# A change to a kernel

A Trainium2 kernel in raw Bass. Each change is traced through the code before it is run; then its result is given, and at the end why.

## The inputs

From the reference program:

~~~python
D_MODEL = 1024
BATCH = 1
SEQ = 512
DEPTH = 2
DEC_BATCH = 8
DEC_SEQ = 8
PAST_LEN = 1024
PAGE_SIZE = 128
HEAD_DIM = 64
SWA_WIDTH = D_MODEL // 2
N_Q_HEADS = SWA_WIDTH // HEAD_DIM
N_KV_HEADS = 2
Q_PER_KV = N_Q_HEADS // N_KV_HEADS
KV_WIDTH = N_KV_HEADS * HEAD_DIM
WINDOW = 128
ROPE_THETA = 500000.0
ROT_DIM = HEAD_DIM // 4
POOL_WINDOWS = (2, 4, 8, 16)
N_POOL_GROUPS = 4
POOL_WIDTH = D_MODEL // 4
POOL_GROUP = POOL_WIDTH // N_POOL_GROUPS
POOL_STATE = max(POOL_WINDOWS) - 1
N_MEM = 256
N_X_HEADS = 4
X_WIDTH = N_X_HEADS * HEAD_DIM
N_BRANCH = 3
IN_COLS = POOL_WIDTH + SWA_WIDTH + 2 * KV_WIDTH + X_WIDTH + N_BRANCH * D_MODEL
SPLITS = (POOL_WIDTH,
          POOL_WIDTH + SWA_WIDTH,
          POOL_WIDTH + SWA_WIDTH + KV_WIDTH,
          POOL_WIDTH + SWA_WIDTH + 2 * KV_WIDTH,
          POOL_WIDTH + SWA_WIDTH + 2 * KV_WIDTH + X_WIDTH)
D_FF = 256 * math.ceil(8 * D_MODEL / 3 / 256)
ALPHA = (2 * DEPTH) ** 0.25
BETA = (8 * DEPTH) ** -0.25
~~~

The reference program's inputs, by name, type and shape:

~~~text
x_prompt: float32 [1, 512, 1024]
x_sample: float32 [8, 8, 1024]
cache_swa_k: float32 [2, 8, 128, 2, 64]
cache_swa_v: float32 [2, 8, 128, 2, 64]
state_pool: float32 [2, 8, 15, 256]
cache_mem_k: float32 [2, 8, 256, 4, 64]
cache_mem_v: float32 [2, 8, 256, 4, 64]
mem_prompt: float32 [1, 256, 1024]
w_mem_k: float32 [2, 1024, 256]
w_mem_v: float32 [2, 1024, 256]
ffn1_w_gate: float32 [2, 1024, 2816]
ffn1_w_up: float32 [2, 1024, 2816]
ffn1_w_down: float32 [2, 2816, 1024]
ln1_g: float32 [2, 1024]
ln1_b: float32 [2, 1024]
w_in: float32 [2, 1024, 4352]
pool_mix: float32 [2, 4, 64, 64]
pool_scale: float32 [2, 256]
attn_sink: float32 [2, 8]
w_br_pool: float32 [2, 256, 1024]
w_br_swa: float32 [2, 512, 1024]
w_br_cross: float32 [2, 256, 1024]
w_o: float32 [2, 1024, 1024]
ln2_g: float32 [2, 1024]
ln2_b: float32 [2, 1024]
ffn2_w_gate: float32 [2, 1024, 2816]
ffn2_w_up: float32 [2, 1024, 2816]
ffn2_w_down: float32 [2, 2816, 1024]
ln3_g: float32 [2, 1024]
ln3_b: float32 [2, 1024]
~~~

## The kernel

This version passes the check below. Parts that the changes do not touch are left out, as marked.

~~~python
from contextlib import ExitStack
import concourse.bass as bass
from concourse import mybir
F32 = mybir.dt.float32
F32R = mybir.dt.float32r
ALU = mybir.AluOpType
ACT = mybir.ActivationFunctionType
AX = mybir.AxisListType
L = 2
P = 128
D = 1024
KC = D // P
KP = KC // 2
T_PROMPT = 512
DEC_B, DEC_T = 8, 8
T = T_PROMPT + DEC_B * DEC_T
# ... lines 17 to 20 left out
WIN = 128
N_MEM = 256
# ... lines 23 to 83 left out
H_FORM = {"P1": 0, "P5": 1, "P2": 2, "P6": 3, "P3": 4, "P7": 5, "P4": 6}
H_GROUPS = [[(0, 2), (2, 7)] for _ in range(FC // 2)]
H_GROUPS[9], H_GROUPS[10] = [(0, 2), (2, 4)], [(0, 2), (2, 3), (3, 4)]
PARTED = (6, 12, 18)
def h_place(j, h):
    return (2 * (j % 2) + h) if j // 2 in LAST else ((0, 7), (2, 4))[j % 2][h]
GROUPS = [("swa_sample",), ("cross_sample",)]
for _n in range(N_BLK):
    GROUPS += [("swa", _n, 0), ("swa", _n, 1), ("cross", _n)]
NG = len(GROUPS)
S_ORDER = ["var0", "q2"]
T_ORDER = ["mean0", "q3", "v"]
# ... lines 96 to 102 stand in the diff
T_ORDER += [("merge", m) for m in range(KC)] + ["mean1", "mean2"]
S_USE = {k: i for i, k in enumerate(S_ORDER)}
T_USE = {k: i for i, k in enumerate(T_ORDER)}
NS, NT = len(S_ORDER), len(T_ORDER)
C_COS, C_SIN, C_ID, C_ONES = 0, T, 2 * T, 2 * T + P
C_MASK = 2 * T + 2 * P
C_MSC = C_MASK + 2 * P
C_MSN = C_MSC + P
C_INVW = C_MSN + 4 * 64
C_TAB = C_INVW + 2
NCST = C_TAB + 32
P_LN, P_MIX, P_SCALE, P_SINK, P_SROW = 0, 48, 48 + 256, 48 + 256 + 2, 48 + 256 + 10
# ... lines 115 to 117 left out
TMP = XP_P + DEC_B * XP_S
def build(nc, wblk, wg, wd, wt_d, x0, mem0, cst_d, par_d, mks_d, mvs_d, kcs_d, vcs_d, sps_d,
          y_out, kT_out, v_out, poolp_out, pools_out, mk_out, mv_out, kc_out, vc_out):
    with ExitStack() as ctx:
        def sb(name, shape, dt=F32):
            return ctx.enter_context(nc.sbuf_tensor(name, [P] + shape, dt))
        def sem(name):
            return ctx.enter_context(nc.semaphore(name))
# ... lines 126 to 130 left out
        xps_t = sb("xps", [2 * DEC_B * XP_S])
        XT, WA, WB, HT, SCR = 4 * 7 * 4 * TH * 2, 24576, 28672, 3 * 7 * 4 * TH * 2, 14 * 4 * TH
        sizes = (XT, WA, WB, HT, SCR)
        base = (nc.sbuf_base + 31) // 32 * 32
        region = ctx.enter_context(nc.sbuf_tensor("region", [P, sum(sizes) // 4], F32))
        assert nc.sbuf_base == base + sum(sizes), (nc.sbuf_base, base)
        o_xt, o_wa, o_wb, o_ht, o_scr = (sum(sizes[:i]) for i in range(5))
        def at(name, off, shape, dt=F32):
            return nc.alloc_sbuf_tensor_at(name, [P] + shape, dt, offset=base + off)
        xth, xtl = at("xth", o_xt, [KP, 7, TH], F32R), at("xtl", o_xt + XT // 2, [KP, 7, TH], F32R)
        xh, xl = at("xh", o_xt, [KC, T], F32R), at("xl", o_xt + KC * T * 4, [KC, T], F32R)
        GB = o_xt + 2 * KC * T * 4
        gates = at("gates", GB, [N_GATE_EARLY * T])
        CB = GB + T * 4
# ... lines 145 to 150 stand in the diff
        rawB = at("rawB", o_wb + 12288, [2048])
        fraw = [rawA, rawB]
        raw = rawA[:, :].rearrange("p (s n) -> p s n", s=2)
        wh = hiA[:, :].rearrange("p (s n) -> p s n", s=2)
        wl = loA[:, :].rearrange("p (s n) -> p s n", s=2)
        yh, yl = at("yh", o_wb, [KC, T], F32R), at("yl", o_wb + KC * T * 4, [KC, T], F32R)
        x_tail = [at("xh_tail", o_xt + 3 * TH * 4, [512], F32R), at("xl_tail", o_xt + XT // 2 + 3 * TH * 4, [512], F32R)]
        x_head = [[at(f"{n}_head{f}", o_ht + (0 if f else 16384) + 2048 * i, [512], F32R)
                   for i, n in enumerate(("wh", "wl"))] for f in range(2)]
        xbh, xbl = at("xbh", o_ht + HT - KP * TH * 4, [KP, TH], F32R), at("xbl", o_wb + 20480, [KP, TH], F32R)
        hth, htl = at("hth", o_ht, [3, 7, TH], F32R), at("htl", o_ht + HT // 2, [3, 7, TH], F32R)
        MB = o_ht + 8192
        assert o_wb + 2 * KC * T * 4 == MB
        mgh, mgl = at("mgh", MB, [KC * T], F32R), at("mgl", MB + KC * T * 4, [KC * T], F32R)
        memh, meml = at("memh", o_ht, [KC, N_MEM], F32R), at("meml", o_ht + 8192, [KC, N_MEM], F32R)
        mwh = at("mwh", o_scr, [2, 1024], F32R)
        mwl = at("mwl", o_ht + 32768, [2, 1024], F32R)
        raw_mem = rawB[:, :].rearrange("p (s n) -> p s n", s=2)
        qwh, qwl = at("qwh", o_ht + 16000, [2, 1024], F32R), at("qwl", o_ht + 40192, [2, 1024], F32R)
        assert 11 * TH * 4 <= 16000 and 16000 + 8192 <= HT // 2 and HT // 2 + 11 * TH * 4 <= 40192 and 40192 + 8192 <= HT
        owh, owl = at("owh", o_xt + 3 * TH * 4, [2, 7 * TH], F32R), at("owl", o_xt + XT // 2 + 3 * TH * 4, [2, 7 * TH], F32R)
        assert 4 * TH >= 1024
        mem = at("mem", o_ht + 16384, [KC, N_MEM])
        mtmp = at("mtmp", o_ht + 24576, [L, 4 * N_MEM])
        off = MB
        parts = {}
        for name, n in (("q", 4 * T), ("k", T), ("v", 5 * P), ("xq", 2 * T), ("xpp", 2 * XP_P),
                        ("prob0", 4 * 256), ("prob1", 4 * 256), ("pt", 2 * 512), ("qbd", DEC_B * 64),
                        ("xbd", 2 * DEC_B * 32)):
            parts[name] = at(name, off, [n])
# ... lines 181 to 187 left out
        xps = xps_t[:, :].rearrange("p (c b t) -> p c b t", c=2, b=DEC_B)
        pt = parts["pt"]
        prob = [parts["prob0"], parts["prob1"]]
        swapped = [parts["prob1"][:, 0:T], parts["pt"][:, 0:T]]
        qbd = parts["qbd"][:, :].rearrange("p (b r) -> p b r", b=DEC_B)
        xbd = parts["xbd"][:, :].rearrange("p (c b r) -> p c b r", c=2, b=DEC_B)
        hf = at("hf", o_scr, [8, TH])
        u2, u3, c11, c12, c22 = (at(n, o_scr + (8 + i) * TH * 4, [TH])
                                 for i, n in enumerate(("u2", "u3", "c11", "c12", "c22")))
        tf = at("tf", o_ht + 32768, [2, 4, TH])
        assert 32768 + 2 * 4 * TH * 4 <= HT - KP * TH * 4
        lnsum = at("lnsum", o_scr + 12 * TH * 4, [T])
        tmp = at("tmp", o_scr, [4, TMP])
        o_mem = o_scr + (4 * TMP * 4 + 31) // 32 * 32
        mk, mv = at("mk", o_mem, [2, N_MEM]), at("mv", o_mem + 2 * N_MEM * 4, [2, N_MEM])
        assert o_mem + 4 * N_MEM * 4 <= o_scr + SCR
        pair = [ctx.enter_context(nc.psum_tensor(f"pair{i}", [P, 2, 512], F32)) for i in range(2)]
        S = ctx.enter_context(nc.psum_tensor("S", [P, 2, 512], F32))
        TP = ctx.enter_context(nc.psum_tensor("TP", [P, 2, 512], F32))
# ... lines 207 to 209 left out
        fa, fs3, fs1 = S[:, 1, :], TP[:, 0, :], TP[:, 1, :]
        ident = cst[:, C_ID:C_ID + P]
# ... lines 212 to 218 left out
        def out_bank(m, h):
            if m < 6:
                return pair[m % 2][:, h, 0:TH]
            return (S, TP)[m % 2][:, 1, 0:TH]
# ... lines 223 to 230 left out
        cst_in, x_in, par_in = sem("cst_in"), sem("x_in"), sem("par_in")
        mem_in = [sem(f"mem_in{i}") for i in range(4)]
        raw_in = [sem("raw_in0"), sem("raw_in1")]
        raw_mem_in = [sem("raw_mem_in0"), sem("raw_mem_in1")]
        fraw_in = [sem("fraw_in0"), sem("fraw_in1")]
        mem_out, memkv_in = sem("mem_out"), sem("memkv_in")
        caches_in, values_in, state_in = sem("caches_in"), sem("values_in"), sem("state_in")
        stored, final_out = sem("stored"), sem("final_out")
        w_hi, w_lo = sem("w_hi"), sem("w_lo")
        f_hi, f_lo, f_lo_p = sem("f_hi"), sem("f_lo"), sem("f_lo_p")
        f_a21, f_sum = sem("f_a21"), sem("f_sum")
        blk_done, f_done = sem("blk_done"), sem("f_done")
        ep_set, p1_copied = sem("ep_set"), sem("p1_copied")
        al_act, al_dve, al_free = sem("al_act"), sem("al_dve"), sem("al_free")
        de_read, de_free, ep_free = sem("de_read"), sem("de_free"), sem("ep_free")
        c11_silu, c12_silu = sem("c11_silu"), sem("c12_silu")
        h_ready, h_hi, h_lo = sem("h_ready"), sem("h_hi"), sem("h_lo")
        xf_hi, xf_lo, xf_full = sem("xf_hi"), sem("xf_lo"), sem("xf_full")
        xt_sums, xt_hi, xt_lo = sem("xt_sums"), sem("xt_hi"), sem("xt_lo")
        head_silu, head_out, tail_add = sem("head_silu"), sem("head_out"), sem("tail_add")
        pair_free = [sem("pair_free0"), sem("pair_free1")]
        s_free, t_free = sem("s_free"), sem("t_free")
        x_hi = sem("x_hi")
        x_lo, x_lo_p = sem("x_lo"), sem("x_lo_p")
        x_full = sem("x_full")
        mem_hi, mem_ready = sem("mem_hi"), sem("mem_ready")
        half_done, half_added = sem("half_done"), sem("half_added")
        sum_ready, chunk_sum, mean_done, cent = sem("sum_ready"), sem("chunk_sum"), sem("mean_done"), sem("cent")
        sq_ready, sq_sum, sq_used, std_ready, normed = sem("sq_ready"), sem("sq_sum"), sem("sq_used"), sem("std_ready"), sem("normed")
        rot_clear, rot_in, rope_done, v_done = sem("rot_clear"), [sem("rot_in0"), sem("rot_in1")], sem("rope_done"), sem("v_done")
# ... lines 261 to 266 stand in the diff
        block = ctx.enter_context(nc.Block())
        def pq(l, off):
            return l * PAIRS + (PAIR_MEM + off)
        def n_use(l, off):
            return l * PAIRS + (PAIR_MEM + off)
        def s_count(l, name):
            return l * NS + S_USE[name]
        def t_count(l, name):
            return l * NT + T_USE[name]
        def done(fb, *what):
            return fb * len(RUN) + RUN_AT[what]
        def filled(fb, *what):
            return fb * len(HIGH) + HIGH_AT[what]
# ... lines 280 to 340 left out
        def half(h):
            return slice(h * TH, (h + 1) * TH)
# ... lines 343 to 352 left out
        def score_view(t, kind):
# ... lines 354 to 357 left out
            if kind == "cross_sample":
# ... lines 359 to 363 left out
            return t[:, :].rearrange("p (a b k) -> p a b k", a=2, b=2)
        def out_parts(i):
            g = GROUPS[i]
            o = TP[:, 0, :]
            if g[0] in ("swa", "cross"):
                c0 = 2 + 2 * g[2] if g[0] == "swa" else 6
                return [(lambda y: y[:, c0:c0 + 2, g[1] * WIN:(g[1] + 1) * WIN],
                         o[:, 0:256].rearrange("p (c t) -> p c t", c=2))]
            if g[0] == "swa_sample":
                return [(lambda y, kv=kv, gg=gg: y[kv * HD:(kv + 1) * HD, 2 + gg, T_PROMPT:T].rearrange("p (b t) -> p b t", b=8),
                         o.rearrange("p (b kv g t) -> p b kv g t", b=8, kv=2, g=4)[kv * HD:(kv + 1) * HD, :, kv, gg, :])
                        for kv in range(2) for gg in range(4)]
# ... lines 376 to 381 stand in the diff
        def _(sp):
            def load_block(qq, s):
                b = qq * 2 + s
                dst, arrived, _ = raw_of(qq)
                if 2 <= qq < PAIR_MEM:
                    sp.wait_ge(w_lo, b - 3)
                elif qq >= PAIR_MEM:
                    sp.wait_ge(w_lo, b - 1)
                sp.dma_start(dst[:, s, :], wblk[b]).then_inc(arrived[s], 16)
            def load_pair(qq):
                for s in range(2):
                    load_block(qq, s)
            def swap_rows(l, i):
# ... lines 395 to 399 left out
                for a in (0, HD):
                    for to, of in ((a, a + 8), (a + 8, a)):
                        sp.dma_start(swapped[i % 2][to:to + 8, :], chunk_in(i)[of:of + 8, :]).then_inc(rot_in[i % 2], 16)
# ... lines 403 to 440 left out
            for l in range(L):
                sp.dma_start(mk_out[l], mtmp[:, l, 0:2 * N_MEM]).then_inc(mem_out, 16)
                sp.dma_start(mv_out[l], mtmp[:, l, 2 * N_MEM:]).then_inc(mem_out, 16)
            for l in range(L):
                for u in range(2, LOADS):
# ... lines 446 to 449 left out
                    if u == 8:
                        src = kcs_d[l].rearrange("p (b k) -> p b k", b=DEC_B)[:, :, DEC_T:WIN]
# ... lines 452 to 457 left out
                sp.dma_start(vcs[:, :, :].rearrange("p b k -> p (b k)"), vcs_d[l]).then_inc(caches_in, 16)
                sp.dma_start(mcs[:, :, :].rearrange("p c k -> p (c k)"), mks_d[l]).then_inc(caches_in, 16)
# ... lines 460 to 474 left out
                sp.wait_ge(scores_done, l * NG + 2)
                sp.dma_start(mcs[:, :, :].rearrange("p c k -> p (c k)"), mvs_d[l]).then_inc(values_in, 16)
# ... lines 477 to 480 left out
                sp.wait_ge(t_free, t_count(l, "v") + 2)
# ... lines 482 to 503 left out
        def _(act):
# ... lines 505 to 507 left out
            act.sem_inc(t_free, 1)
            def round_w(qq, s):
# ... lines 510 to 517 left out
                nc.scalar.activation(split_of(qq)[0][:, s, 0:1024], src[:, s, :], ACT.Copy).then_inc(w_hi, 1)
            def fill(fb, u, prod):
# ... lines 520 to 528 left out
                nc.scalar.activation(slot((hiA, hiB), prod, n), src, ACT.Copy).then_inc(f_hi, 1)
            def fill_head(fb, g, q):
# ... lines 531 to 547 left out
                nc.scalar.activation(head_slot(f, 0, g, q), src, ACT.Copy).then_inc(f_hi, 1)
            def fill_tail(fb, p):
# ... lines 550 to 553 left out
                nc.scalar.activation(tail_slot(fb % 2, 0, p), fraw[p // 4][:, (p % 4) * 512:(p % 4) * 512 + 512],
                                     ACT.Copy).then_inc(f_hi, 1)
            def fill_a21(fb, u):
# ... lines 557 to 560 left out
                nc.scalar.activation(fa[:, 0:n], fraw[u % 2][:, 3 * n:4 * n], ACT.Copy).then_inc(f_a21, 1)
            def round_sums(fb, i):
                act.wait_ge(xt_sums, fb * KP + i + 1)
                nc.scalar.activation(xth[:, i, 3:7, :], tf[:, i % 2, :, :], ACT.Copy).then_inc(xt_hi, 1)
            def round_hidden(fb, n, group):
                forms = slice(*H_GROUPS[n][group])
                act.wait_ge(h_ready, h_count(fb, n, group))
                act.wait_ge(mem_out, 64)
                nc.scalar.activation(hth[:, n % 3, forms, :], hf[:, forms, :], ACT.Copy).then_inc(h_hi, 1)
            act.wait_ge(small_set, 1)
            nc.scalar.activation(small[:, 60:61], small[:, 61:62], ACT.Copy)
            for i in range(4):
                act.wait_ge(mem_in[i], 16)
                cs = slice(2 * i, 2 * i + 2)
                nc.scalar.activation(memh[:, cs, :], mem[:, cs, :], ACT.Copy).then_inc(mem_hi, 1)
# ... lines 576 to 579 left out
            for i in range(PAIR_MEM):
                for s in range(2):
                    act.wait_ge(blk_done, 2 * i + s + 1 if i % 2 == 0 else 2 * i + 2)
                    n = (2 * (i % 2) + s) * N_MEM
                    nc.scalar.activation(mtmp[:, i // 2, n:n + N_MEM], pair[s][:, 0, 0:N_MEM], ACT.Copy).then_inc(pair_free[s], 1)
# ... lines 585 to 587 left out
                if i in (1, 2):
                    act.wait_ge(x_in, 16)
                    for c in range(KC):
                        nc.scalar.activation(x_form((xth, xbh), i - 1, c), x[:, c, half(i - 1)], ACT.Copy).then_inc(xf_hi, 1)
# ... lines 592 to 598 left out
            def copy_p1(fb, u):
# ... lines 600 to 606 left out
                nc.scalar.activation(ep, al[u % 2], ACT.Copy).then_inc(p1_copied, 1)
# ... lines 608 to 644 left out
            def ffn(fb):
                for u in range(HEADS, FU + 1):
# ... lines 647 to 654 left out
                    if old:
                        act.wait_ge(f_done, done(fb, u - 1, "P7"))
                        nc.scalar.activation(u3[:, :], al[(u - 1) % 2], ACT.Copy).then_inc(al_act, 1)
# ... lines 658 to 660 left out
                    def copy_u2():
# ... lines 662 to 664 left out
                        nc.scalar.activation(u2[:, :], al[u % 2], ACT.Copy).then_inc(al_act, 1)
# ... lines 666 to 778 left out
            for l in range(L):
# ... lines 780 to 786 left out
                for i in range(5):
# ... lines 788 to 792 left out
                    src = (pair[0], pair[1], S, TP, pair[0])[i]
                    nc.scalar.activation(two(chunk_in(i)), halves(src), ACT.Copy,
                                         scale=HD ** -0.5 if i < 4 else 1.0).then_inc(pair_free[i % 2], 1)
                    if i in (2, 3):
                        act.drain().then_inc((s_free, t_free)[i - 2], 1)
                in_blk(2, 1)
                act.wait_ge(rope_done, l * 5 + 2)
                nc.scalar.activation(two(chunk_in(5)), halves(pair[1]), ACT.Copy).then_inc(pair_free[1], 1)
                round_w(pq(l, Q_IN + 3), 1)
                act.wait_ge(v_done, l + 1)
                nc.scalar.activation(v[:, 0:4, :], TP[:, 0, :].rearrange("p (s c) -> p s c", s=4), ACT.Copy)
                nc.scalar.activation(v[0:64, 4, :], TP[0:64, 1, 0:P], ACT.Copy).then_inc(t_free, 1)
                for c in range(2):
                    in_blk(3, c)
                    nc.scalar.activation(two(xq[:, c, :]), halves(pair[c]), ACT.Copy, scale=HD ** -0.5).then_inc(pair_free[c], 1)
                    round_w(pq(l, Q_IN + 4), c)
                def softmax_exp(i):
                    kind = GROUPS[i][0]
                    f = first_key(GROUPS[i])
                    act.wait_ge(max_ready, l * NG + i + 1)
                    src = score_view(S if kind in ("cross", "cross_sample") else prob[i % 2], kind)
                    dst = score_view(prob[i % 2], kind)
                    na = 1 if kind == "cross_sample" else 2
                    for j in range(2 * na):
                        last = nc.scalar.activation(dst[:, j // 2, j % 2, f:], src[:, j // 2, j % 2, f:], ACT.Exp,
                                                    bias=small[:, j:j + 1], accum_out=small[:, 8 + j:9 + j])
                    if kind in ("cross", "cross_sample"):
                        last.then_inc(s_free, 1)
                        act.drain().then_inc(exp_done, 1)
                    else:
                        nc.scalar.activation(small[:, 16:20], small[:, 4:8], ACT.Exp).then_inc(exp_done, 1)
                def copy_pt(i):
                    kind = GROUPS[i][0]
                    act.wait_ge(tr_done, l * NG + i + 1)
                    if kind == "swa_sample":
# ... lines 828 to 840 stand in the diff
                def pool_hi(c):
                    act.wait_ge(mix_done, l * 2 + c + 1)
                    nc.scalar.activation(two(yh[:, c, :]), halves(S), ACT.Copy, scale=par[:, P_SCALE + c:P_SCALE + c + 1]).then_inc(y_hi, 1)
                softmax_exp(0)
                for i in range(NG):
                    copy_pt(i)
                    if i in (4, 5):
# ... lines 848 to 853 stand in the diff
                        nc.scalar.activation(xpp[:, i, POOL_STATE + TH:XP_P], pair[i][:, 1, 0:T_PROMPT - TH], ACT.Copy)
                        nc.scalar.activation(xps[:, i, :, POOL_STATE:XP_S],
                                             pair[i][:, 1, T_PROMPT - TH:TH].rearrange("p (b t) -> p b t", b=8),
                                             ACT.Copy).then_inc(pair_free[i], 1)
                        round_w(pq(l, Q_GATES), i)
                    else:
                        gi = i - 2
                        act.wait_ge(blk_done, pq(l, Q_GATES) * 2 + gi + 1)
# ... lines 862 to 868 stand in the diff
                    act.wait_ge(blk_done, qq * 2 + n % 2 + 1)
                    if what < 3:
                        act.wait_ge(merge_sum, l * KC + merge_order(m - 4) + 1)
                        g = (m - 4) * 3 + what
                        nc.scalar.activation(two(gates[:, g * T:(g + 1) * T]), halves(pair[n % 2]), ACT.Tanh,
                                             scale=0.5).then_inc(pair_free[n % 2], 1)
                        round_w(qq + 1, n % 2)
                    else:
                        round_w(qq + 1, n % 2)
                        act.wait_ge(merge_sum, l * KC + merge_order(m) + 1)
                        nc.scalar.activation(mgh[:, m * T:(m + 1) * T], tmp[:, merge_order(m) % 2, 0:T],
                                             ACT.Copy).then_inc(merge_hi, 1)
# ... lines 881 to 891 left out
        def _(dve):
# ... lines 893 to 901 left out
            def first_sums(fb, u):
# ... lines 903 to 906 left out
                nc.vector.tensor_tensor(TP[:, :, 0:n], a21, a11_a22, ALU.subtract).then_inc(f_sum, 1)
# ... lines 908 to 913 left out
            def sums_of_x(fb, k):
                even, odd = slice(4 * k, 4 * k + 4, 2), slice(4 * k + 1, 4 * k + 4, 2)
# ... lines 916 to 936 left out
            for i in range(4):
                cs = slice(2 * i, 2 * i + 2)
# ... lines 939 to 971 left out
            def rest_of_hidden(fb, n, group):
                forms = slice(*H_GROUPS[n][group])
# ... lines 974 to 1098 left out
            def center(l, n, h):
                dve.wait_ge(mean_done, l * 6 + (2 * n + h + 1))
                for c in range(KC):
                    nc.vector.tensor_tensor(x[:, c, half(h)], x[:, c, half(h)], TP[:, h, 0:TH], ALU.subtract).then_inc(cent, 1)
# ... lines 1103 to 1111 left out
            def norm_plain(l):
# ... lines 1113 to 1132 left out
                dve.drain().then_inc(t_free, 1)
# ... lines 1134 to 1142 left out
            def norm_head(l, n):
# ... lines 1144 to 1185 left out
                dve.drain().then_inc(t_free, 1)
# ... lines 1187 to 1196 left out
            def norm_last(l):
# ... lines 1198 to 1206 left out
                dve.drain().then_inc(t_free, 1)
# ... lines 1208 to 1211 left out
            for l in range(L):
# ... lines 1213 to 1259 left out
                def softmax_max(i):
                    kind = GROUPS[i][0]
                    f = first_key(GROUPS[i])
                    dve.wait_ge(scores_done, l * NG + i + 1)
                    s4, p4 = score_view(S, kind), score_view(prob[i % 2], kind)
                    if kind == "swa":
                        for a in range(2):
                            m = cst[:, C_MASK + f:C_MASK + 2 * P].unsqueeze(1).to_broadcast([P, 2, 2 * P - f])
                            last = nc.vector.tensor_tensor(p4[:, a, :, f:], s4[:, a, :, f:], m, ALU.add)
                        last.then_inc(s_free, 1)
                    elif kind == "swa_sample":
                        for a in range(2):
                            m = cst[:, C_MSC:C_MSC + P].unsqueeze(1).to_broadcast([P, 2, P])
                            nc.vector.tensor_tensor(p4[:, a, :, 0:P], s4[:, a, :, 0:P], m, ALU.add)
                            m = cst[:, C_MSN + a * 128:C_MSN + a * 128 + 128].rearrange("p (b k) -> p b k", b=2)
                            last = nc.vector.tensor_tensor(p4[:, a, :, P:192], s4[:, a, :, P:192], m, ALU.add)
# ... lines 1276 to 1279 left out
                    src = p4 if masked else s4
                    nj = 2 if kind == "cross_sample" else 4
# ... lines 1282 to 1296 left out
                def softmax_div(i):
                    kind = GROUPS[i][0]
                    f = first_key(GROUPS[i])
                    nj = 2 if kind == "cross_sample" else 4
                    dve.wait_ge(exp_done, l * NG + i + 1)
# ... lines 1302 to 1306 left out
                    p4 = score_view(prob[i % 2], kind)
                    for j in range(nj):
                        pj = p4[:, j // 2, j % 2, f:]
                        last = nc.vector.tensor_scalar(pj, pj, small[:, 20 + j:21 + j], 0.5, ALU.mult, ALU.mult)
                    last.then_inc(prob_ready, 1)
                def y_before(i):
                    return l * (NG + 2) + i + max(0, min(2, i - 3))
                def out_lo(i):
                    dve.wait_ge(y_hi, y_before(i) + 1)
                    for dst, src in out_parts(i):
                        last = nc.vector.tensor_tensor(dst(yl), src, dst(yh).bitcast(F32), ALU.subtract)
                    last.then_inc(t_free, 1)
                def pool_lo(c):
                    dve.wait_ge(y_hi, l * (NG + 2) + 4 + 2 * c + 1)
                    nc.vector.scalar_tensor_tensor(out=two(yl[:, c, :]), in0=halves(S), scalar=par[:, P_SCALE + c:P_SCALE + c + 1],
                                                   in1=two(yh[:, c, :]).bitcast(F32), op0=ALU.mult, op1=ALU.subtract).then_inc(s_free, 1)
                softmax_max(0)
                rest_w(pq(l, Q_IN + 4), 1)
                softmax_div(0)
                for i in range(NG):
                    if i + 1 < NG:
                        softmax_max(i + 1)
                    if i in (4, 5):
# ... lines 1330 to 1336 stand in the diff
                    rest_w(qq + 1, n % 2)
                    if what == 3:
                        o = merge_order(m)
                        acc = tmp[:, o % 2, 0:T]
                        dve.wait_ge(blk_done, qq * 2 + n % 2 + 1)
                        for s in range(2):
                            had = [e for e in range(s, n, 2) if MERGE_STEPS[e][0] < 3 and MERGE_STEPS[e][1] == m]
                            if had:
                                dve.wait_ge(pair_free[s], n_use(l, Q_MERGE + had[-1] // 2) + 2)
                        part = (acc, tmp[:, 2, 0:T], tmp[:, 3, 0:T])
                        sources = [(2, pair[n % 2], pair_free[n % 2]), (0, S, s_free), (1, TP, t_free)]
                        if n == len(MERGE_STEPS) - 1:
                            sources[0:2] = sources[1::-1]
# ... lines 1350 to 1358 left out
                        mt = slice(m * T, (m + 1) * T)
# ... lines 1360 to 1379 left out
        def _(pool):
# ... lines 1381 to 1437 left out
            def windows(c, t0, t1):
                def view(t):
                    return (tmp[:, t, 0:XP_P].unsqueeze(1),
                            tmp[:, t, XP_P:TMP].rearrange("p (b t) -> p b t", b=DEC_B))
# ... lines 1442 to 1457 left out
            for l in range(L):
# ... lines 1459 to 1463 left out
                for c in range(2):
# ... lines 1465 to 1467 left out
                    ds_ = tmp[:, c, T_PROMPT:T].rearrange("p (b t) -> p b t", b=DEC_B)
                    for h in range(2):
                        a = slice(h * 64, h * 64 + 64)
# ... lines 1471 to 1475 left out
                    for h in range(2):
                        a = slice(h * 64, h * 64 + 64)
# ... lines 1478 to 1494 left out
        def _(pe):
# ... lines 1496 to 1520 left out
            def project_first(l, qq, u):
                lag = KC // 2
                for h in range(2):
# ... lines 1524 to 1535 left out
                    for s, bank in enumerate((S, TP)):
# ... lines 1537 to 1541 left out
                        else:
                            pe.wait_ge(t_free, t_count(l, "q3") + 1)
# ... lines 1544 to 1549 left out
            for l in range(L):
                for s in range(2):
                    begin(l * 2, s, l * 2)
                    for c in range(KC):
                        pe.wait_ge(mem_ready, c // 2 + 1)
                        last = mm3(lambda h: pair[s][:, 0, 0:N_MEM], wt(s, c, split_of(2 * l)),
# ... lines 1556 to 1559 left out
                for j in range(2):
                    js = slice(j * P, (j + 1) * P)
# ... lines 1562 to 1566 left out
            def mean(l, n, h):
# ... lines 1568 to 1571 left out
                if h == 0:
                    pe.wait_ge(t_free, t_count(l, f"mean{n}") + 1)
                if n != 1 and h == 1:
                    fb = 2 * l + n // 2
                    for w in range(3):
                        pe.wait_ge(chunk_sum, chunk_sum_count(fb, w))
                        nc.tensor.matmul(TP[:, 1, 0:TH], ones, chunk_sum_place(w), start=w == 0, stop=False)
                    pe.wait_ge(tail_add, tail_count(fb, 3, 1))
                    for c in (KC - 2, KC - 1):
                        last = nc.tensor.matmul(TP[:, 1, 0:TH], ones, x[:, c, half(1)], start=False, stop=c == KC - 1)
                    last.then_inc(mean_done, 1)
                elif n == 1:
                    nc.tensor.matmul(TP[:, h, 0:TH], ones, lnsum[:, half(h)], start=True, stop=True).then_inc(mean_done, 1)
                else:
                    nc.tensor.matmul(TP[:, h, 0:TH], ones, lnsum[:, half(0)], start=True, stop=False)
                    nc.tensor.matmul(TP[:, h, 0:TH], ones, lnsum[:, half(1)], start=False, stop=True).then_inc(mean_done, 1)
# ... lines 1588 to 1597 left out
            def product(fb, u, prod):
# ... lines 1599 to 1620 left out
                for i in range(n):
# ... lines 1622 to 1632 left out
                    cols = slice(i * P, (i + 1) * P)
                    wt_hi = slot((hiA, hiB), prod, n * P)[:, cols]
                    wt_lo = slot((loA, loB), prod, n * P)[:, cols]
                    start = i == 0 and prod in ("P1", "P5")
                    nc.tensor.matmul(bank, wt_hi, xt[0], start=start, stop=False, skip_group_check=True)
                    nc.tensor.matmul(bank, wt_hi, xt[1], start=False, stop=False, skip_group_check=True)
                    last = nc.tensor.matmul(bank, wt_lo, xt[0], start=False, stop=i == n - 1, skip_group_check=True)
                last.then_inc(f_done, 1)
            def head(fb):
# ... lines 1642 to 1652 left out
                def chunk(g, w, h, c):
# ... lines 1654 to 1659 left out
                    cols = slice(c // 2 * P, c // 2 * P + P)
                    last = mm3(lambda _: head_bank(g, w, h), [head_slot(f, part, g, q_no)[:, cols] for part in range(2)],
# ... lines 1662 to 1691 left out
            def tail(fb):
                l, n = fb // 2, 2 * (fb % 2)
                for h in range(2):
                    for p in range(KC):
# ... lines 1696 to 1702 left out
                        for i in range(4):
# ... lines 1704 to 1708 left out
                            cols = slice(i * P, (i + 1) * P)
                            last = mm3(lambda _: pair[w % 2][:, p % 2, 0:TH],
                                       [tail_slot(fb % 2, part, p)[:, cols] for part in range(2)],
# ... lines 1712 to 1727 left out
            for l in range(L):
                ffn(2 * l)
                def scores(i):
# ... lines 1731 to 1733 left out
                    if g[0] == "swa":
                        _, n, two_of = g
                        f = first_key(g)
                        for j in range(4):
                            a = slice((j // 2) * HD, (j // 2) * HD + HD)
                            last = nc.tensor.matmul(s4[:, j // 2, j % 2, f:], q[a, 2 * two_of + j % 2, n * WIN:(n + 1) * WIN],
                                                    k[a, (n - 1) * WIN + f:(n + 1) * WIN], start=True, stop=True)
                    elif g[0] == "cross":
                        pe.wait_ge(memkv_in, l * 32 + 32)
                        for j in range(4):
                            a = slice((j // 2) * HD, (j // 2) * HD + HD)
                            last = nc.tensor.matmul(s4[:, j // 2, j % 2, :], xq[a, j % 2, g[1] * WIN:(g[1] + 1) * WIN],
                                                    mk[a, j % 2, :], start=True, stop=True)
                    elif g[0] == "swa_sample":
                        pe.wait_ge(qbd_ready, l + 1)
                        pe.wait_ge(caches_in, l * 48 + 48)
                        for b in range(DEC_B):
                            t, r = b // 2, (b % 2) * 64
                            o = s4[r:r + 64, t // 2, t % 2, :]
                            nc.tensor.matmul(o[:, 0:P], qbd[:, b, :], kcs[:, b, :], start=True, stop=True)
                            last = nc.tensor.matmul(o[:, P:192], qbd[:, b, :], k[:, T_PROMPT:T], start=True, stop=True)
                    else:
                        pe.wait_ge(xbd_ready, l + 1)
                        for b in range(DEC_B):
                            t, r = b // 4, (b % 4) * 32
                            for c in range(2):
                                last = nc.tensor.matmul(s4[r:r + 32, 0, t, :], xbd[:, c, b, :],
                                                        mcs[:, c, b * N_MEM:(b + 1) * N_MEM], start=(c == 0), stop=(c == 1),
                                                        tile_position=(0, r))
                    last.then_inc(scores_done, 1)
# ... lines 1764 to 1770 stand in the diff
                            cols = slice(t * P, (t + 1) * P)
                            nc.tensor.transpose(TP[:, 0, cols], p4[:, t // 2, t % 2, 0:P], ident)
                            last = nc.tensor.transpose(TP[0:64, 1, cols], p4[:, t // 2, t % 2, P:192], ident)
                    elif g[0] == "cross_sample":
# ... lines 1775 to 1781 stand in the diff
                                last = nc.tensor.transpose(TP[:, kc, j * P:(j + 1) * P],
                                                           p4[:, j // 2, j % 2, kc * P:(kc + 1) * P], ident)
# ... lines 1784 to 1791 stand in the diff
                            for kc in range(k0, 2):
                                for half_of in range(2):
                                    j = 2 * half_of + c
                                    a = slice(half_of * HD, half_of * HD + HD)
                                    head = 2 * c + half_of
                                    w = v[:, g[1] - 1 + kc, a] if g[0] == "swa" else mv[:, kc, head * HD:(head + 1) * HD]
                                    last = nc.tensor.matmul(o[a, c * P:(c + 1) * P], w,
                                                            pt[:, kc * 512 + j * P:kc * 512 + (j + 1) * P],
# ... lines 1800 to 1819 stand in the diff
                    pe.wait_ge(s_free, s_count(l, ("mix", c)) + 1)
                    for h in range(2):
                        last = nc.tensor.matmul(S[:, h, 0:TH], par[:, P_MIX + c * P:P_MIX + (c + 1) * P],
                                                tmp[:, c, h * TH:(h + 1) * TH], start=True, stop=True)
                    last.then_inc(mix_done, 1)
                project_first(l, pq(l, Q_IN), n_use(l, Q_IN))
                project(l, pq(l, Q_IN + 2), 0, n_use(l, Q_IN + 2))
                project(l, pq(l, Q_IN + 2), 1, n_use(l, Q_IN + 2))
                project(l, pq(l, Q_IN + 3), 0, n_use(l, Q_IN + 3))
                pe.wait_ge(pair_free[1], n_use(l, Q_IN + 2) + 2)
                pe.wait_ge(t_free, t_count(l, "v") + 1)
                for t in range(4):
                    nc.tensor.transpose(TP[:, 0, t * P:(t + 1) * P], chunk_in(5)[:, t * P:(t + 1) * P], ident)
                nc.tensor.transpose(TP[0:64, 1, 0:P], chunk_in(5)[:, T_PROMPT:T], ident).then_inc(v_done, 1)
                project(l, pq(l, Q_IN + 3), 1, n_use(l, Q_IN + 3))
                scores(0)
                for i in range(NG):
                    if 0 < i < NG - 1:
                        scores(i + 1)
# ... lines 1839 to 1844 stand in the diff
                    if i < 2:
                        project(l, pq(l, Q_IN + 4), i, n_use(l, Q_IN + 4), between, 6 if i == 0 else 4)
                    else:
                        project(l, pq(l, Q_GATES + (i - 2) // 2), i % 2, n_use(l, Q_GATES + (i - 2) // 2), between)
                    values(i)
                for n, (what, m) in enumerate(MERGE_STEPS):
                    s = n % 2
                    qq, u = pq(l, Q_MERGE + n // 2), n_use(l, Q_MERGE + n // 2)
                    if what < 3:
                        project(l, qq, s, u)
                        continue
                    begin(qq, s, u)
                    cross, pool, swa = (pair[s], (6, 7)), (S, (0, 1)), (TP, (2, 3, 4, 5))
                    for dst, tiles in (pool, cross, swa) if n == 0 else (cross, pool, swa):
                        if n == 0 and dst is pair[s]:
                            pe.wait_ge(t_free, t_count(l, ("pv", NG - 1)) + 2)
                        if dst is S:
                            pe.wait_ge(s_free, s_count(l, ("merge", merge_order(m))) + 1)
                        if dst is TP:
                            pe.wait_ge(t_free, t_count(l, ("merge", merge_order(m))) + 1)
# ... lines 1865 to 1883 left out
                for h in range(2):
                    for m in range(4, KC):
# ... lines 1886 to 1888 left out
                        elif h == 0:
                            begin(qq, s)
                            pe.wait_ge(*((t_free, t_count(l, "mean1") + 1) if s else (s_free, s_count(l, "var1") + 1)))
# ... lines 1892 to 1904 left out
def _tiles(w, cols, np):
    return w[:, cols].reshape(-1, P, P).transpose(1, 0, 2).reshape(P, -1)
def pack_weights(a, np):
    perm = np.array([(kv * 4 + g) * HD + d for g in range(4) for kv in range(2) for d in range(HD)])
    blocks = []
    for l in range(L):
        for w in (a["w_mem_k"][l], a["w_mem_v"][l]):
            blocks += [_tiles(w, slice(c * P, (c + 1) * P), np) for c in range(2)]
    for l in range(L):
# ... lines 1914 to 1916 left out
        for w in [swq[:, perm], k, v, xq, pool] + early:
            blocks += [_tiles(w, slice(c * P, (c + 1) * P), np) for c in range(w.shape[1] // P)]
        br = np.concatenate([a["w_br_pool"][l], a["w_br_swa"][l][perm], a["w_br_cross"][l]])
        for what, m in MERGE_STEPS:
            src, c0 = (br, 0) if what == 3 else (gate, what * D)
            blocks.append(_tiles(src, slice(c0 + m * P, c0 + (m + 1) * P), np))
        blocks += [_tiles(a["w_o"][l], slice(m * P, (m + 1) * P), np) for m in range(KC)]
# ... lines 1924 to 1941 left out
def constants(np):
    f = np.float32
    c = np.zeros((P, NCST), f)
    pos = np.concatenate([np.arange(T_PROMPT), np.tile(1024 + np.arange(DEC_T), DEC_B)]).astype(f)
# ... lines 1946 to 1971 left out
def kernel(**inputs):
# ... lines 1973 to 1978 left out
    xs = a["x_sample"].reshape(DEC_B * DEC_T, D)
# ... lines 1980 to 1991 left out
    mk = a["cache_mem_k"].reshape(L, DEC_B, N_MEM, 2, P)
    mv = a["cache_mem_v"].reshape(L, DEC_B, 2, P, 256)
    kc = a["cache_swa_k"].reshape(L, DEC_B, WIN, P)
    vc = a["cache_swa_v"].reshape(L, DEC_B, WIN, P)
    sp = a["state_pool"].reshape(L, DEC_B, POOL_STATE, 2, P)
    wg, wd, wt = pack_units(a, np)
    arrays = {
# ... lines 1999 to 2008 left out
        "kcs": kc.transpose(0, 3, 1, 2).reshape(L, P, -1),
        "vcs": vc.transpose(0, 2, 1, 3).reshape(L, P, -1),
# ... lines 2011 to 2013 left out
    outs = {
        "y": (P, KC, T), "kT": (L, P, P + 64), "v": (L, P + 64, P), "poolp": (L, P, 2, POOL_STATE),
        "pools": (L, P, 2, DEC_B, POOL_STATE), "mk_out": (L, P, 512), "mv_out": (L, P, 512),
        "kc_out": (L, P, DEC_B, WIN - DEC_T), "vc_out": (L, WIN - DEC_T, DEC_B * P),
# ... lines 2018 to 2027 left out
    pools = r["pools"].transpose(0, 3, 4, 2, 1).reshape(L, DEC_B, POOL_STATE, 256)
    kco = r["kc_out"].transpose(0, 2, 3, 1)
    vco = r["vc_out"].reshape(L, WIN - DEC_T, DEC_B, P).transpose(0, 2, 1, 3)
    return (
        y[:T_PROMPT][None], y[T_PROMPT:].reshape(DEC_B, DEC_T, D),
        kT[:, :P].reshape(L, 1, WIN, 2, HD), v[:, :P].reshape(L, 1, WIN, 2, HD),
        r["poolp"].transpose(0, 3, 2, 1).reshape(L, 1, POOL_STATE, 256),
        r["mk_out"].reshape(L, P, 2, N_MEM).transpose(0, 3, 2, 1).reshape(L, 1, N_MEM, 4, HD),
        r["mv_out"].reshape(L, P, 2, 256).transpose(0, 2, 1, 3).reshape(L, 1, N_MEM, 4, HD),
        np.concatenate([kco, kT[:, P:].reshape(L, DEC_B, DEC_T, P)], axis=2).reshape(L, DEC_B, WIN, 2, HD),
        np.concatenate([vco, v[:, P:].reshape(L, DEC_B, DEC_T, P)], axis=2).reshape(L, DEC_B, WIN, 2, HD),
        pools,
    )
~~~

## The check

Each version is built for the chip and then run in the instruction-level simulator with its race detector on. The run must end, and the outputs must be finite and agree with the reference within bounds. A version can fail by a data race, a semaphore race, a deadlock, NaN or inf, wrong values, a read of memory that it has not written, or a refusal by the build. The simulator fills memory that was never written with NaN and refuses most reads of bytes that still belong to an earlier tile.

## Change 1, to the kernel above

~~~diff
--- before.py
+++ after.py
@@ -96,7 +96,7 @@
 S_ORDER += [("scores", 0)]
 for _i in range(NG):
     S_ORDER += [("scores", _i + 1)] * (_i + 1 < NG)
-    T_ORDER += [("tr", _i), ("pv", _i)]
+    T_ORDER += ([("tr", 0), ("turn", 0)], [("turn", 1)])[_i] if _i < 2 else [("tr", _i), ("pv", _i)]
     if _i in (4, 5):
         S_ORDER += [("mix", _i - 4)]
 S_ORDER += [("merge", m) for m in range(KC)] + ["var1", "var2"]
@@ -145,6 +145,7 @@
         mcs = at("mcs", CB, [2, DEC_B * N_MEM])
         kcs = at("kcs", CB + 16384, [DEC_B, WIN])
         vcs = at("vcs", CB + 16384 + 4096, [DEC_B, WIN])
+        turned_in = at("turned_in", CB + 16384, [512])
         hiA, loA = at("hiA", o_wa, [4 * 512], F32R), at("loA", o_wa + 8192, [4 * 512], F32R)
         rawA = at("rawA", o_wa + 16384, [2048])
         hiB, loB = at("hiB", o_wb, [3 * 512], F32R), at("loB", o_wb + 6144, [3 * 512], F32R)
@@ -261,6 +262,7 @@
         qbd_ready, xbd_ready = sem("qbd_ready"), sem("xbd_ready")
         scores_done, max_ready, exp_done, prob_ready = sem("scores_done"), sem("max_ready"), sem("exp_done"), sem("prob_ready")
         tr_done, pv_done, y_hi = sem("tr_done"), sem("pv_done"), sem("y_hi")
+        side_free, o_copied, turned = sem("side_free"), sem("o_copied"), sem("turned")
         diff_ready, mix_done = sem("diff_ready"), sem("mix_done")
         merge_sum, merge_hi, merge_ready = sem("merge_sum"), sem("merge_hi"), sem("merge_ready")
         small_set = sem("small_set")
@@ -376,6 +378,8 @@
             return [(lambda y, c=c, h=h: y[h * HD:(h + 1) * HD, 6 + c, T_PROMPT:T].rearrange("p (b t) -> p b t", b=8),
                      o.rearrange("p (c b h t) -> p c b h t", c=2, b=8, h=4)[h * HD:(h + 1) * HD, c, :, 2 * c + h, :])
                     for c in range(2) for h in range(2)]
+        def out_rows(i):
+            return (turned_in[:, :], pt[:, 512:1024])[i]
         def first_key(group):
             return WIN if group[0] == "swa" and group[1] == 0 else 0
         @block.sync
@@ -828,13 +832,19 @@
                         nc.scalar.activation(pt[:, 0:512], TP[:, 0, :], ACT.Copy)
                         nc.scalar.activation(pt[0:64, 512:1024], TP[0:64, 1, :], ACT.Copy).then_inc(t_free, 1)
                     elif kind == "cross_sample":
-                        nc.scalar.activation(pt[:, 0:512], TP[:, 0, :], ACT.Copy).then_inc(t_free, 1)
+                        nc.scalar.activation(pt[:, 0:512], TP[:, 1, :], ACT.Copy).then_inc(side_free, 1)
                     elif first_key(GROUPS[i]):
                         nc.scalar.activation(pt[:, 512:1024], TP[:, 1, :], ACT.Copy).then_inc(t_free, 1)
                     else:
                         nc.scalar.activation(pt[:, :].rearrange("p (a n) -> p a n", a=2), TP[:, :, :], ACT.Copy).then_inc(t_free, 1)
+                def copy_o(i):
+                    act.wait_ge(pv_done, l * NG + i + 1)
+                    nc.scalar.activation(out_rows(i), TP[:, i, :], ACT.Copy).then_inc(o_copied, 1)
                 def out_hi(i):
-                    act.wait_ge(pv_done, l * NG + i + 1)
+                    if i < 2:
+                        act.wait_ge(turned, l * 2 + i + 1)
+                    else:
+                        act.wait_ge(pv_done, l * NG + i + 1)
                     for dst, src in out_parts(i):
                         last = nc.scalar.activation(dst(yh), src, ACT.Copy)
                     last.then_inc(y_hi, 1)
@@ -848,6 +858,8 @@
                         pool_hi(i - 4)
                     if i + 1 < NG:
                         softmax_exp(i + 1)
+                    if i in (1, 2):
+                        out_hi(i - 1)
                     if i < 2:
                         in_blk(4, i)
                         nc.scalar.activation(xpp[:, i, POOL_STATE:POOL_STATE + TH], pair[i][:, 0, 0:TH], ACT.Copy)
@@ -862,7 +874,10 @@
                         nc.scalar.activation(two(gates[:, gi * T:(gi + 1) * T]), halves(pair[gi % 2]), ACT.Tanh,
                                              scale=0.5).then_inc(pair_free[gi % 2], 1)
                         round_w(pq(l, Q_GATES + 1 + gi // 2), gi % 2)
-                    out_hi(i)
+                    if i < 2:
+                        copy_o(i)
+                    else:
+                        out_hi(i)
                 act.wait_ge(stored, (2 + 7) * (l + 1) * 16)
                 for n, (what, m) in enumerate(MERGE_STEPS):
                     qq = pq(l, Q_MERGE + n // 2)
@@ -1330,7 +1345,10 @@
                         pool_lo(i - 4)
                     if i + 1 < NG:
                         softmax_div(i + 1)
-                    out_lo(i)
+                    if i in (1, 2):
+                        out_lo(i - 1)
+                    if i >= 2:
+                        out_lo(i)
                     rest_w(pq(l, Q_GATES + i // 2), i % 2)
                 for n, (what, m) in enumerate(MERGE_STEPS):
                     qq = pq(l, Q_MERGE + n // 2)
@@ -1764,7 +1782,8 @@
                 def transposes(i):
                     g = GROUPS[i]
                     pe.wait_ge(prob_ready, l * NG + i + 1)
-                    pe.wait_ge(t_free, t_count(l, ("tr", i)) + 1)
+                    if g[0] != "cross_sample":
+                        pe.wait_ge(t_free, t_count(l, ("tr", i)) + 1)
                     p4 = score_view(prob[i % 2], g[0])
                     if g[0] == "swa_sample":
                         for t in range(4):
@@ -1775,7 +1794,7 @@
                         for t in range(2):
                             for kc in range(2):
                                 cols = slice((t * 2 + kc) * P, (t * 2 + kc + 1) * P)
-                                last = nc.tensor.transpose(TP[:, 0, cols], p4[:, 0, t, kc * P:(kc + 1) * P], ident)
+                                last = nc.tensor.transpose(TP[:, 1, cols], p4[:, 0, t, kc * P:(kc + 1) * P], ident)
                     else:
                         for kc in range(first_key(g) // P, 2):
                             for j in range(4):
@@ -1784,8 +1803,11 @@
                     last.then_inc(tr_done, 1)
                 def values(i):
                     g = GROUPS[i]
-                    pe.wait_ge(t_free, t_count(l, ("pv", i)) + 1)
-                    o = TP[:, 0, :]
+                    if g[0] == "cross_sample":
+                        pe.wait_ge(side_free, l + 1)
+                    else:
+                        pe.wait_ge(t_free, t_count(l, ("turn" if i == 0 else "pv", i)) + 1)
+                    o = TP[:, 1 if g[0] == "cross_sample" else 0, :]
                     if g[0] in ("swa", "cross"):
                         k0 = first_key(g) // P
                         for c in range(2):
@@ -1800,20 +1822,29 @@
                                                             start=(kc == k0), stop=(kc == 1))
                     elif g[0] == "swa_sample":
                         for b in range(DEC_B):
-                            cols = slice(b * 64, (b + 1) * 64)
-                            nc.tensor.matmul(o[:, cols], vcs[:, b, :], pt[:, cols], start=True, stop=False)
-                            last = nc.tensor.matmul(o[:, cols], v[0:64, 4, :], pt[0:64, 512 + b * 64:512 + (b + 1) * 64],
-                                                    start=False, stop=True)
+                            r, cols = (b % 2) * 64, slice((b // 2) * P, (b // 2 + 1) * P)
+                            nc.tensor.matmul(o[r:r + 64, cols], pt[:, b * 64:(b + 1) * 64], vcs[:, b, :],
+                                             start=True, stop=False, skip_group_check=True)
+                        for t in range(4):
+                            last = nc.tensor.matmul(o[:, t * P:(t + 1) * P], pt[0:64, 512 + t * P:512 + (t + 1) * P],
+                                                    v[0:64, 4, :], start=False, stop=True, skip_group_check=True)
                     else:
                         pe.wait_ge(values_in, l * 16 + 16)
-                        for b in range(DEC_B):
-                            for c in range(2):
-                                for kc in range(2):
-                                    col = ((b // 4) * 2 + kc) * P + (b % 4) * 32
-                                    last = nc.tensor.matmul(o[:, (c * 8 + b) * 32:(c * 8 + b + 1) * 32],
-                                                            mcs[:, kc, b * N_MEM + c * P:b * N_MEM + (c + 1) * P],
-                                                            pt[:, col:col + 32], start=(kc == 0), stop=(kc == 1))
+                        for t in range(2):
+                            for kc in range(2):
+                                for r in range(0, P, 32):
+                                    b, col = 4 * t + r // 32, (t * 2 + kc) * P + r
+                                    last = nc.tensor.matmul(o[r:r + 32, t * 256:(t + 1) * 256], pt[:, col:col + 32],
+                                                            mcs[:, kc, b * N_MEM:(b + 1) * N_MEM], start=(kc == 0), stop=(kc == 1),
+                                                            tile_position=(0, r))
                     last.then_inc(pv_done, 1)
+                def turn(i):
+                    pe.wait_ge(o_copied, l * 2 + i + 1)
+                    pe.wait_ge(t_free, t_count(l, ("turn", i)) + 1)
+                    for t in range(4):
+                        to = (t, t // 2 + 2 * (t % 2))[i] * P
+                        last = nc.tensor.transpose(TP[:, 0, to:to + P], out_rows(i)[:, t * P:(t + 1) * P], ident)
+                    last.then_inc(turned, 1)
                 def mix(c):
                     pe.wait_ge(par_in, l * 16 + 16)
                     pe.wait_ge(diff_ready, l * 2 + c + 1)
@@ -1839,6 +1870,8 @@
                     def between():
                         if i == 0:
                             scores(1)
+                        if i in (1, 2):
+                            turn(i - 1)
                         transposes(i)
                         if i in (4, 5):
                             mix(i - 4)
~~~

### Trace

1. Hunks, in order.
- T_ORDER: groups 0 and 1 now list ("tr",0), ("turn",0), ("turn",1) in place of four uses of TP, so NT falls by one.
- `turned_in`: [512] F32 at CB+16384, on the first 2048 bytes of `kcs`.
- Semaphores `side_free`, `o_copied`, `turned` are new.
- `out_rows(i)`: `turned_in` or `pt[:, 512:1024]`.
- ScalarE: cross_sample `copy_pt` reads TP bank 1 and increments `side_free`. `copy_o` is new, and `out_hi` for 0 and 1 waits on `turned` and runs one trip later.
- VectorE: `out_lo(0)` and `out_lo(1)` run one trip later.
- TensorE: cross_sample transposes and values move to TP bank 1, and its `t_free` wait goes. Sample values swap their operands, and `turn(i)` joins `between`.

2. Counting `t_free`. Let a = `t_count(l, ("tr",0))`; then turn 0 = a+1, turn 1 = a+2 and tr 2 = a+3. One initial `act.sem_inc(t_free, 1)` gives the pattern that a use waits for its index plus 1, meaning every earlier use is freed. The increments in this stretch are `copy_pt(0)`, `out_lo(0)` and `out_lo(1)`: three for three uses. `copy_pt(1)` now increments `side_free`. The totals agree with NT.

3. Trip 0. TensorE runs `scores(1)`, `transposes(0)` (t_free at a+1) and `values(0)`, which waits for a+2 from `copy_pt(0)`. ScalarE ends the trip with `copy_o(0)`, which reads TP bank 0 after `pv_done`. VectorE does `softmax_max(1)` and `softmax_div(1)`. Every wait is met by work that precedes it.

4. Does `turned_in` damage live `kcs`? `scores(0)` is the reader, and it precedes `values(0)` on TensorE, whose matmuls complete in program order by the Trainium skill's TensorE page. `copy_o(0)` waits for `pv_done`, so the reads are over. Gate 8 spans CB+16128 to CB+18432 and is written at i = 10, after `blk_done` of a projection that follows `turn(0)`. The next layer's load waits are left out. Nothing printed goes wrong here.

5. Trip 1. TensorE: `scores(2)`, then `turn(0)` with `o_copied` at l*2+1 and `t_free` at a+2, both met. `transposes(1)` has no `t_free` wait. Is bank 1 still being read? Its reader `copy_pt(0)` raised `t_free` to a+2, for which `values(0)` already waited. ScalarE then runs `copy_pt(1)`, `softmax_exp(2)`, `out_hi(0)` after `turned`, and `copy_o(1)` after `values(1)`. VectorE runs `softmax_max(2)`, `softmax_div(2)` and `out_lo(0)`, which brings `t_free` to a+3. The trip completes.

6. Trip 2 on TensorE: `scores(3)`, then in `between` first `turn(1)`. It needs `o_copied` at l*2+2, given by `copy_o(1)`, and `t_free` at a+3, given by `out_lo(0)`. It runs. Next is `transposes(2)`. GROUPS[2] is ("swa", 0, 0), so the guard `if g[0] != "cross_sample":` keeps `pe.wait_ge(t_free, t_count(l, ("tr", i)) + 1)`, which is a+4. The only increment left to give the fourth unit is that of `out_lo(1)`.

7. Who runs `out_lo(1)`? VectorE at i = 2, after `softmax_max(3)` and `softmax_div(3)`, and it waits for `y_hi` from `out_hi(1)`. ScalarE issues `out_hi(1)` in its trip 2 under `if i in (1, 2): out_hi(i - 1)`. That line stands after `copy_pt(i)` and `softmax_exp(i + 1)`. `copy_pt(2)` begins with `act.wait_ge(tr_done, l * NG + i + 1)`, which is l*NG+3, and `transposes(2)` makes that increment.

8. Could something break that circle? `turn(1)` increments `turned`, not `tr_done`. `tr_done` reached l*NG+2 from groups 0 and 1, one per group. ScalarE is blocked at `copy_pt(2)` on its in-order stream, so neither `softmax_exp(3)` nor `out_hi(1)` is issued. VectorE is itself stopped in `softmax_div(3)` on `exp_done`, which is a second way round the same circle. The waits are: TensorE on `t_free`, VectorE on `exp_done` then `y_hi`, ScalarE on `tr_done`, TensorE again. Group 1 escaped only because its transposes carry no `t_free` wait.

9. Remaining place: sample values. For b = 0, start=True writes partitions 0 to 63, columns 0 to 127. For b = 2, start=True writes the same two quadrants at columns 128 to 255. The Trainium skill's PSUM page says such a matmul clears the written bits of the whole 2 KiB bank on the quadrants it touches. After b = 6 and 7 only columns 384 to 511 keep their bits. The following start=False matmuls with `v[0:64, 4, :]` for t = 0, 1, 2 then overwrite the cache part in place of adding; only t = 3 adds. `skip_group_check=True` silences the check that might object. Six of eight sample batches would lose their cached values.

10. Cross sample values: for each t the four r are separate quadrants, and kc = 0 and kc = 1 finish before t = 1 starts, so clearing does no harm. Column mapping: block t of `out_rows(1)` goes to `t // 2 + 2 * (t % 2)`, hence column c*256 + b*32, as `out_parts` reads it. For group 0, block t holds rows (b%2)*64, so column b*64 agrees too. All new copies of PSUM are on ScalarE, with full fp32 words, which is legal.

11. `pt[:, 512:1024]` as `out_rows(1)`: its earlier reader is `values(0)`, and its next writer is `copy_pt(2)`, which is after `turn(1)` through `tr_done`. No conflict arises.

12. Weighing. Two faults stand. The lost accumulation in step 9 would give wrong finite values, but those would count only if the run ended. The circle of steps 6 to 8 closes in layer 0 at group 2 on every schedule, since it rests on program order and counts alone. The forecast is that TensorE stops at `transposes(2)` for ever, so the version should fail as a deadlock.

Verdict before the run: it deadlocks (chance of passing: 2 in 100).

### Result

The version deadlocked.

~~~text
DeadlockException: Deadlock detected!
simulate(): machine quiescent with 65 timeline(s) still parked — deadlock:
  core 0 I-12823: parked on SemWait { wait: SyncWait { sync_type: semaphore, id: 122, ant_name: Some("f_hi"), wait_mode: sem_ge_imm, wait_value: Some(238), wait_reg: None }, receive_overhead_ns: 35 }
  core 0 I-17984: parked on SemWait { wait: SyncWait { sync_type: semaphore, id: 154, ant_name: Some("t_free"), wait_mode: sem_ge_imm, wait_value: Some(7), wait_reg: None }, receive_overhead_ns: 29 }
[cut]
~~~

## Trying a fix

Steps 6 to 8 found it: `t_free` 7 is `transposes(2)`, a+4 with a = 3, lacking `out_lo(1)`. The `f_hi` 238 waiter is not printed; the message is cut. Both delayed halves must precede group 2's circular waits. Step 9's lost sums need each pair closed before the next start.

~~~diff
--- before.py
+++ after.py
@@ -854,4 +854,6 @@
                 softmax_exp(0)
                 for i in range(NG):
+                    if i in (1, 2):
+                        out_hi(i - 1)
                     copy_pt(i)
                     if i in (4, 5):
@@ -859,6 +861,4 @@
                     if i + 1 < NG:
                         softmax_exp(i + 1)
-                    if i in (1, 2):
-                        out_hi(i - 1)
                     if i < 2:
                         in_blk(4, i)
@@ -1340,4 +1340,6 @@
                 softmax_div(0)
                 for i in range(NG):
+                    if i in (1, 2):
+                        out_lo(i - 1)
                     if i + 1 < NG:
                         softmax_max(i + 1)
@@ -1346,6 +1348,4 @@
                     if i + 1 < NG:
                         softmax_div(i + 1)
-                    if i in (1, 2):
-                        out_lo(i - 1)
                     if i >= 2:
                         out_lo(i)
@@ -1826,7 +1826,8 @@
                             nc.tensor.matmul(o[r:r + 64, cols], pt[:, b * 64:(b + 1) * 64], vcs[:, b, :],
                                              start=True, stop=False, skip_group_check=True)
-                        for t in range(4):
-                            last = nc.tensor.matmul(o[:, t * P:(t + 1) * P], pt[0:64, 512 + t * P:512 + (t + 1) * P],
-                                                    v[0:64, 4, :], start=False, stop=True, skip_group_check=True)
+                            if b % 2:
+                                t = b // 2
+                                last = nc.tensor.matmul(o[:, cols], pt[0:64, 512 + t * P:512 + (t + 1) * P],
+                                                        v[0:64, 4, :], start=False, stop=True, skip_group_check=True)
                     else:
                         pe.wait_ge(values_in, l * 16 + 16)
~~~

`turn(1)` precedes `transposes(2)`, so `out_hi(1)` and `out_lo(1)` can now run first and supply the seventh unit; counts and the order of `y_hi` stay. Group 0's half moves likewise, after `turn(0)`. Each sample pair adds its new keys before the next start clears bits. The remaining risk is a left-out wait, or a race over `turned_in` when layer 1 reloads `kcs`; passing is likely. Chance of passing: 85 in 100.

The patched version passed the check.

The pass confirms that the run ends with values within bounds and without a race; the patched version was not run on a chip. The patch cures the circle and keeps the change. Moving group 0's half was not needed for that: `transposes(1)` carries no `t_free` wait. `copy_pt(1)` stood behind `turn(0)` before the patch too, through `transposes(1)` and `tr_done`; it now also stands behind `out_hi(0)`. `softmax_max(2)` now stands behind `turn(0)` through `out_lo(0)`, an order that the cure does not need. The regrouped sample values were never tested alone, so step 9's fault is not proven by a run.

## Why change 1 failed

The rule is that of in-order streams: a wait placed ahead of the work that feeds it never ends, so a chip would hang too (not run). Before the change `out_hi(1)` and `out_lo(1)` ran in trip 1, ahead of every wait of trip 2. For the sample values, the Trainium skill's PSUM page gives the rule: a start clears the written bits of the bank on its quadrants, so a sum still open there is overwritten.

The trace in hindsight. The forecast before the first run was right, and steps 6 to 8 decided it. The first result settles the deadlock and says nothing on step 9, since no values were compared. The patched version passed with both places mended, so step 9 rests on the PSUM page and the code. Step 4 left the next layer's load open, as those lines are left out; the pass, with the race detector on, shows no harm there.

To carry over. When a change postpones the step that frees a buffer to a later loop trip, list on each engine what stands before it in that trip, and check that no wait ahead of it depends on that very free.
